# A change to a kernel

A Trainium2 kernel in raw Bass. Each change is traced through the code before it is run; then its result is given, and at the end why.

## The inputs

From the reference program:

~~~python
D_MODEL = 1024
BATCH = 1
SEQ = 128
DEPTH = 2
DEC_BATCH = 1
DEC_SEQ = 256
PAST_LEN = 128
GRID_W = 64
N_EVEN = (DEPTH + 1) // 2
N_ODD = DEPTH // 2
EPS = 1e-6
GLA_HEADS = 4
GLA_DK = D_MODEL // 16
GLA_DV = D_MODEL // 8
GLA_RANK = 16
GLA_CHUNK = 64
GLA_GATE_TAU = 16.0
GMLP_GROUPS = 4
GMLP_DIM = D_MODEL // 8
GMLP_CHUNK = 128
ATT_HEADS = 8
ATT_KV_HEADS = 2
HEAD_DIM = D_MODEL // ATT_HEADS
Q_BLOCK = 128
ROPE_THETA = 10000.0
MOE_GROUPS = 4
MOE_PER_GROUP = 8
N_EXPERTS = MOE_GROUPS * MOE_PER_GROUP
MOE_TOPK = 2
D_EXPERT = D_MODEL // 4
GLA_QK_W = GLA_HEADS * GLA_DK
GLA_V_W = GLA_HEADS * GLA_DV
GMLP_W = GMLP_GROUPS * GMLP_DIM
EVEN_SPLITS = (GLA_QK_W, 2 * GLA_QK_W, 2 * GLA_QK_W + GLA_V_W, 2 * GLA_QK_W + 2 * GLA_V_W,
               2 * GLA_QK_W + 2 * GLA_V_W + GLA_RANK, 2 * GLA_QK_W + 2 * GLA_V_W + 2 * GLA_RANK,
               2 * GLA_QK_W + 2 * GLA_V_W + 2 * GLA_RANK + GMLP_W)
EVEN_MIX = GLA_V_W + GMLP_W
ATT_Q_W = ATT_HEADS * HEAD_DIM
~~~

The reference program's inputs, by name, type and shape:

~~~text
x_prompt: float32 [1, 128, 1024]
x_sample: float32 [1, 256, 1024]
state_gla: float32 [1, 1, 2, 4, 64, 128]
cache_k: float32 [1, 1, 128, 2, 128]
cache_v: float32 [1, 1, 128, 2, 128]
c: float32 [1, 1024]
c_ctx: float32 [1024]
w_mod: float32 [2, 1024, 6144]
b_mod: float32 [2, 6144]
norm1_g: float32 [2, 1024]
norm2_g: float32 [2, 1024]
w_in_even: float32 [1, 1024, 2592]
w_gate_up: float32 [1, 2, 16, 256]
b_gate_up: float32 [1, 2, 256]
gla_norm_g: float32 [1, 128]
w_spatial: float32 [1, 4, 128, 128]
b_spatial: float32 [1, 4, 128]
w_out_even: float32 [1, 1024, 1024]
w_in_odd: float32 [1, 1024, 1536]
q_norm_g: float32 [1, 128]
k_norm_g: float32 [1, 128]
w_out_odd: float32 [1, 1024, 1024]
w_router_group: float32 [2, 1024, 4]
b_router_group: float32 [2, 4]
w_router_expert: float32 [2, 1024, 32]
b_router_expert: float32 [2, 32]
w_exp_gate: float32 [2, 32, 1024, 256]
w_exp_up: float32 [2, 32, 1024, 256]
w_exp_down: float32 [2, 32, 256, 1024]
final_norm_g: float32 [1024]
~~~

## The kernel

This version passes the check below. Parts that the changes do not touch are left out, as marked.

~~~python
from contextlib import ExitStack
import numpy as np
import concourse.bass as bass
from concourse import mybir
P = 128
D = 1024
KC = D // P
NB = 3
T = NB * P
EPS = 1e-6
COLS = 512
RING = 6
# ... lines 13 to 17 left out
ATT_HEADS, KV_HEADS, HD = 8, 2, 128
N_EXP, PER_GROUP, MOE_GROUPS = 32, 8, 4
F_EXP = D // 4
PAIRS = N_EXP // 2
# ... lines 22 to 31 left out
U32 = mybir.dt.uint32
# ... lines 33 to 35 left out
def shape_constants():
# ... lines 37 to 53 left out
    ang = np.concatenate([row, col], axis=-1)
    rope = np.stack([np.cos(ang), np.sin(ang)], axis=1).astype(np.float32)
    rope = np.ascontiguousarray(rope.reshape(2, P, 2, HD // 2).transpose(1, 0, 2, 3))
    return {
# ... lines 58 to 63 left out
        "k_dest": np.broadcast_to(1.0 + i[:, None, None] + (T * np.arange(2))[None, :, None] + (P * np.arange(NB))[None, None, :],
# ... lines 65 to 80 left out
MOD_BANKS = {"even": (4, 4), "gate": (7, 7), "norm_1": (4, 5), "router": (4, 5), "places": (4, 5), "norm_2": (2, 3), "attention": (2, 3), "norm_3": (6, 7)}
# ... lines 82 to 90 left out
def weight_chunks():
    def of(group):
        return [("mod", 2 * i + half) for i in mods(group) for half in range(2)]
    first = of("front") + [("even_in", 0), ("even_in", 1)]
    even = iter(of("even"))
    for step in EVEN_PLAN:
        if step == "part":
            first += [next(even), next(even)]
        elif step in ("g0", "vg0", "u0"):
            first.append(("even_in", {"g0": 2, "vg0": 3, "u0": 4}[step]))
    first += of("gate") + [("even_out", n) for n in range(2)] + of("norm_1") + of("router") + of("places")
    second = of("norm_2") + [("odd_in", n) for n in range(3)] + of("attention") + [("odd_out", n) for n in range(2)] + of("norm_3")
    return first, second
FIRST, SECOND = weight_chunks()
# ... lines 105 to 117 left out
def build(nc, d, outs):
    ctx = ExitStack()
    sems = {}
    def S(name):
        if name not in sems:
            sems[name] = ctx.enter_context(nc.semaphore(name))
        return sems[name]
    address = {}
    def sb(name, cols, dt=F32, parts=P):
        address[name] = (nc.sbuf_base + 31) // 32 * 32
        return ctx.enter_context(nc.sbuf_tensor(name, [parts, cols], dt))
    with ctx:
        ring = sb("ring", RING * 4096)
        x_t = sb("x", NB * D)
        h_t = sb("h", NB * D)
        ht_t = sb("ht", KC * T)
        gs_t = sb("shift_scale", 4 * D)
        gt_t = sb("gate_rows", 2 * D)
        ar = sb("arena", 11264)
        ident = sb("ident", P)
        before = sb("before", P)
        iota = sb("iota", P)
        masks = sb("masks", len(LEVELS) * P, U8)
        ones = sb("ones", P)
        pick = sb("pick", 4 + 2 * 32)
        mod_bias = sb("mod_bias", COLS, F32R, parts=64)
        pick_bias = sb("pick_bias", 2 * 32, F32R, parts=64)
        cond_t = sb("cond_silu", KC * 34)
        small = sb("small", 272)
# ... lines 147 to 153 stand in the diff
        GS = gs_t[:, :].rearrange("p (a s n) -> p a s n", a=2, s=2)
        GT = gt_t[:, :].rearrange("p (s n) -> p s n", s=2)
        RC = ring[:, :].rearrange("p (r k n) -> p r k n", r=RING, k=KC)
        RG = ring[:, :].rearrange("p (r e k n) -> p r e k n", r=RING, e=2, k=KC)
        RD = ring[:, :].rearrange("p (r e k n) -> p r e k n", r=RING, e=2, k=2)
        RS = ring[:, :].rearrange("p (r e n) -> p r e n", r=RING, e=2)
        def bank(b):
            return psum[:, b, :]
        def rounded(name, base, col, cols):
            t = nc.alloc_sbuf_tensor_at(name, [P, cols], F32R, offset=address[base] + 4 * col)
            return t[:, :]
        class View:
            def __init__(self, base):
                self.at, self.base = 0, base
            def __call__(self, cols, pattern=None, parts=P, **sizes):
                v = self.base[0:parts, self.at:self.at + cols]
                self.at += cols
# ... lines 171 to 179 left out
        q_ms, q_rs, q_rt = ([sm(12), sm(12), sm(6)] for _ in range(3))
# ... lines 181 to 183 left out
        mod_part = [vm(COLS) for _ in range(2)]
        front_row = [vm(COLS, parts=4) for _ in range(FRONT)]
        ve = View(ar)
        QK = ve(4 * T, "p (c t) -> p c t", c=4)
        BF = ve(2 * T, "p (c t) -> p c t", c=2)
        BB = ve(2 * T, "p (c t) -> p c t", c=2)
# ... lines 190 to 199 left out
        EX = [H[:, :, :].rearrange("p b n -> p (b n)")[:, i * 1536:(i + 1) * 1536].rearrange("p (c t) -> p c t", c=4) for i in range(2)]
        MASKS_F32 = SG.rearrange("p b n -> p (b n)")[:, 0:len(LEVELS) * P]
        vz = View(gs_t)
        Z = vz(4 * T, "p (c t) -> p c t", c=4)
        EZ = vz(4 * T, "p (c t) -> p c t", c=4)
        AT = vz(T, parts=32)
# ... lines 206 to 229 left out
        QT = H[:, :, :].rearrange("p b n -> p (b n)").rearrange("p (h t) -> p h t", h=8)
        vg_ = View(gs_t)
        PR = [PR0.rearrange("p (h n) -> p h n", h=4), vg_(1536, "p (h n) -> p h n", h=4)]
        PT = vg_(1536, "p (k n) -> p k n", k=3)
        OT = HT
# ... lines 235 to 247 stand in the diff
        g_tmp = vx(12, "p (b n) -> p b n", b=NB)
        e_mask = vx(NB * 32, "p (b n) -> p b n", b=NB)
        top_v = vx(NB * 8, "p (b n) -> p b n", b=NB)
        top_i = vx(NB * 8, "p (b n) -> p b n", b=NB)
        top_f = vx(NB * 2, "p (b n) -> p b n", b=NB)
        gates = vx(6, "p (j b) -> p j b", j=2)
        oh = [vx(NB * 32, "p (b n) -> p b n", b=NB) for _ in range(2)]
        oh_sum = vx(NB * 32, "p (b n) -> p b n", b=NB)
        cnt = vx(NB * 32, "p (b n) -> p b n", b=NB)
        pos = vx(6, "p (j b) -> p j b", j=2)
        i_a = vx(6)
        passed = vx(6 * (MAX_ROUNDS - 1), "p (i k) -> p i k", i=6)
# ... lines 260 to 273 stand in the diff
            if name == "mod":
                l, part = MODS[n // 2]
                c = 2 * part + n % 2
                return d["w_mod"][l].rearrange("(p k) n -> p k n", k=KC)[:, :, c * COLS:(c + 1) * COLS]
            if name == "even_in":
# ... lines 279 to 288 left out
        def rounds_of(eng, l):
            eng.wait_ge(S("rounds_ready"), l + 1)
            return eng.value_load(rounds[0:1, 0:1].bitcast(U32), min_val=0, max_val=MAX_ROUNDS - 1) + 1
# ... lines 292 to 307 left out
        def _(sp):
            def load_chunk(j):
                sp.dma_start(RC[:, slot_of(j)], col_src(j)).then_inc(S(f"chunk_in_{slot_of(j)}"), 16)
            def load_experts(l, a, first_expert, slot):
                w = d[("w_exp_gate", "w_exp_up", "w_exp_down")[a]][l].rearrange("e (p k) n -> p e (k n)", p=P)
                sp.dma_start(RS[:, slot], w[:, bass.ds(first_expert, 2), :]).then_inc(S(f"moe{l}_in_{slot}"), 16)
# ... lines 314 to 323 left out
            for j in range(1, len(FIRST)):
                if j == 4:
                    sp.dma_start(X[:, 0, :], d["x_prompt"][0]).then_inc(S("x_loaded"), 16)
                    sp.dma_start(X[:, 1:3, :], d["x_sample"][0].rearrange("(b p) n -> p b n", p=P)).then_inc(S("x_loaded"), 16)
# ... lines 328 to 330 left out
            def experts(l, before_first):
# ... lines 332 to 335 left out
                R = rounds_of(sp, l)
                with sp.Fori(1, R * (PAIRS // 2)) as i:
                    for u in range(2):
                        first_expert = sp.snap(((i * 2 + u) % PAIRS) * 2)
# ... lines 340 to 342 left out
                        sp.sem_inc(S("slots_freed"), 1)
# ... lines 344 to 346 left out
                        sp.sem_inc(S("slots_freed"), 1)
                        load_experts(l, 2, first_expert, 3 * u + 2)
                return R
            R = experts(0, lambda slot: used_up(sp, last_in(slot, len(FIRST))))
            sp.wait_ge(S("moe0_gate_up"), R * PAIRS - 1)
            for j in range(2):
                load_chunk(len(FIRST) + j)
            sp.wait_ge(S("moe0_down"), R * (2 * PAIRS) - 2)
            load_chunk(len(FIRST) + 2)
            sp.wait_ge(S("moe0_gate_up"), R * PAIRS)
            for j in range(3, 5):
                load_chunk(len(FIRST) + j)
            sp.wait_ge(S("moe0_down"), R * (2 * PAIRS))
# ... lines 360 to 365 left out
        def _(pool):
# ... lines 367 to 375 left out
            load(iota[:, :], d["k_iota"])
# ... lines 377 to 409 left out
            def store_rest(group):
                for i in mods(group):
                    pool.wait_ge(S("rest_row_ready"), i - FRONT + 1)
                    _, rows, gains = rest_buffers(i)
# ... lines 414 to 430 left out
            def experts(l):
# ... lines 432 to 436 left out
                pool.wait_ge(S("x_updated"), NB * u)
# ... lines 438 to 441 left out
                def M(name):
                    return S(f"moe{l}_{name}")
                def column(field, q, static):
                    return tab[:, field:field + 1, q:q + 1] if static else tab[:, field:field + 1, bass.ds(q, 1)]
                def one(v):
                    return v.rearrange("p (f o) -> p f o", o=1)
                def gather(q, v, static=False):
                    pool.tensor_copy(one(from_row[v][:, 0:1].bitcast(U32)), column(0, q, static)).then_inc(M("row_looked_up"), 1)
                    pool.wait_ge(M("row_looked_up"), q + 1)
                    pool.indirect_dma_start(XS[v], None, h_rows[l], bass.IndirectOffsetOnAxis(ap=from_row[v][:, 0:1].bitcast(U32), axis=0),
                                            bounds_check=T - 1, oob_is_err=False).then_inc(M(f"gathered_{v}"), 16)
# ... lines 453 to 474 stand in the diff
                    pool.wait_ge(M(f"gathered_{v}"), R * 128 + 16)
            experts(0)
            store_rest("norm_2")
            pool.wait_ge(S("x_updated"), NB * 2)
            load(CK, d["cache_k"][0, 0].rearrange("t g n -> t (g n)"), "odd_small")
            load(CV, d["cache_v"][0, 0].rearrange("t g n -> t (g n)"), "odd_small")
            load(ROPE, d["k_rope"], "odd_small")
            load(GQ, d["q_norm_g"][0].rearrange("(o n) -> o n", o=1).broadcast_to([P, P]), "odd_small")
# ... lines 483 to 494 left out
            load(GS[:, 0, 0, :], d["final_norm_g"].rearrange("(o n) -> o n", o=1).broadcast_to([P, D]), "rows_in")
            for b in range(NB):
                pool.wait_ge(S("h_ready"), NB * 4 + b + 1)
                dst = outs["y_prompt"][0] if b == 0 else outs["y_sample"][0, (b - 1) * P:b * P]
                pool.dma_start(dst, H[:, b, :]).then_inc(S("stored"), 16)
            pool.wait_ge(S("stored"), 16 * 9)
        @block.tensor
        def _(pe):
# ... lines 503 to 506 left out
            def turn(b, ready, count):
                pe.wait_ge(S(ready), count)
                for half in range(2):
                    for kk in range(4):
                        t = pe.transpose(psum[:, 2 * b + half, kk * P:(kk + 1) * P], H[:, b, 4 * half + kk:D:KC], ident[:, :])
# ... lines 512 to 515 left out
            def project(to, b, w, cols=COLS):
                for k in range(KC):
                    mm = pe.matmul(psum[:, to, 0:cols], HT[:, k, b * P:(b + 1) * P], w[:, k, :], start=(k == 0), stop=(k == KC - 1))
# ... lines 519 to 527 left out
            def mod_products(i):
                if i < FRONT:
                    to = i % 2
                    if i >= 2:
                        pe.wait_ge(S("mod_part_sb"), i - 1)
                else:
                    to, sum_bank = MOD_BANKS[group_of(i)]
                    pe.wait_ge(S("mod_part_sb"), i)
                    if (to == sum_bank or scaled(i - 1)) and i > FRONT:
                        pe.wait_ge(S("rest_row_ready"), i - FRONT)
                for half in range(2):
                    w = chunk("mod", 2 * i + half)
                    for r in range(2):
                        for j in range(4):
                            k = 4 * r + j
                            mm = pe.matmul(psum[32 * j:32 * j + 32, to, :], cond_silu[:, k, 2 - 2 * half:34 - 2 * half], w[:, k, :],
                                           start=(half == 0 and r == 0), stop=(half == 1 and r == 1))
                    mm.then_inc(S("mod_part_ps"), 1)
            def mod_sum(i):
# ... lines 547 to 550 left out
                if i < FRONT:
                    (to, gain_bank), parts = FRONT_BANKS[i], mod_part[i % 2]
                else:
                    gain_bank, to = MOD_BANKS[group_of(i)]
# ... lines 555 to 559 left out
                pe.matmul(psum[0:4, to, :], pick[:, 0:4], parts, start=True, stop=False)
                pe.matmul(psum[0:4, to, :], pick_bias[:, 2 * bias:2 * bias + 4], mod_bias[:, :], start=False, stop=True).then_inc(S("mod_sum_ps"), 1)
# ... lines 562 to 566 left out
            def spread(i):
                pe.wait_ge(S("front_row_ready"), i + 1)
                pe.wait_ge(S("consts"), 16 * 6)
                for r in range(4):
# ... lines 571 to 573 left out
                    pe.matmul(bank(6 + c % 2), ident[0:4, r:r + 1].broadcast_to([4, P]), front_row[i], start=True, stop=True).then_inc(S("spread_ps"), 1)
# ... lines 575 to 608 left out
            for j in range(4):
                pe.matmul(psum[:, j, 0:T], WGU[:, j * P:(j + 1) * P], AT[:, :], start=True, stop=True).then_inc(S("decay_ps"), 1)
# ... lines 611 to 613 left out
            def scores(n):
# ... lines 615 to 620 left out
                for r in range(2):
                    rows = slice(64 * r, 64 * r + 64)
                    for i in range(6):
                        b, c = divmod(i, 2)
# ... lines 625 to 653 left out
            for a in range(2):
                for j in range(2):
                    blk = j if a == 0 else 2 * j
                    for h in range(GLA_HEADS):
                        c, r = divmod(h, 2)
# ... lines 659 to 663 left out
            for b in range(NB):
                for h in range(GLA_HEADS):
                    c, r = divmod(h, 2)
                    to = psum[:, b, h * P:(h + 1) * P]
                    mm = pe.matmul(to, ATT[:, 6 * r + 2 * b + c, :], V[:, b, h * P:(h + 1) * P], start=True, stop=(b == 0))
                    if b > 0:
                        fwd = (S0 if b == 1 else S1)[:, 0, h, :]
                        bwd = (S1 if b == 1 else S0)[:, 1, h, :]
                        pe.matmul(to, E2[:, 0, c, (b - 1) * P:b * P], fwd, start=False, stop=False)
                        mm = pe.matmul(to, E2[:, 1, c, (b - 1) * P:b * P], bwd, start=False, stop=True)
                mm.then_inc(S("gla_out"), 1)
            pe.wait_ge(S("vg_normed"), 1)
            for g in range(GROUPS):
                pe.matmul(psum[:, 3 + g, 0:T], WST[:, g, :], VG[:, :, g * P:(g + 1) * P], start=True, stop=True).then_inc(S("spatial_ps"), 1)
# ... lines 678 to 682 left out
            def experts(l):
                u = 2 * l + 1
                def M(name):
                    return S(f"moe{l}_{name}")
# ... lines 687 to 713 left out
                for i in range(6):
                    mm = pe.matmul(psum[:, 6, 0:2 * PLACES], in_slot[:, i, :], in_pair[:, i], start=(i == 0), stop=(i == 5))
                mm.then_inc(S("table_ps"), 1)
                if l == 0:
                    mod_products(mods("places")[0])
                    mod_sum(mods("places")[0])
                def turn_rows(q, v, first=False):
                    pe.wait_ge(M(f"gathered_{v}"), 16 if first else (q - v) * 8 + 16)
                    for half in range(2):
# ... lines 723 to 728 stand in the diff
                    pe.wait_ge(M("x_sb"), q * 2 + 2)
                    if not first:
                        pe.wait_ge(M("hidden"), q)
                    for k in range(KC):
                        for e in range(2):
                            mm = pe.matmul(psum[64 * e:64 * e + 64, 2, :], XT[:, k, 64 * e:64 * e + 64], RG[:, 3 * v:3 * v + 2, e, k, :],
                                           start=(k == 0), stop=(k == KC - 1))
                    mm.then_inc(M("gate_up"), 1)
                    turn_rows(q + 1, 1 - v, first)
                    pe.wait_ge(M("hidden"), q + 1)
                    if not first:
                        pe.wait_ge(M("hidden_t"), q)
# ... lines 741 to 752 stand in the diff
                                mm = pe.matmul(psum[64 * e:64 * e + 64, 4 + n, :], HTS[v][:, k, 64 * e:64 * e + 64],
                                               RD[:, 3 * v + 2, e, k, n * 512:(n + 1) * 512], start=(k == 0), stop=(k == 1))
                        mm.then_inc(M("down"), 1)
                def landed(q, v):
                    return (q - v) * 8 + 16
                turn_rows(0, 0, first=True)
                pair(0, 0, first=True)
                pair(1, 1)
                R = rounds_of(pe, l)
# ... lines 762 to 767 stand in the diff
            w = chunk("odd_in", 1)
            for b in range(NB):
                project(1 + b, b, w).then_inc(S("odd_in_ps"), 1)
            w = chunk("odd_in", 2)
            for i in range(6):
                part, b = divmod(i, 3)
# ... lines 774 to 777 left out
                cols = slice(256 * part, 256 * part + 256)
                project((4 + i) % 8, b, w[:, :, cols], 256).then_inc(S("odd_in_ps"), 1)
# ... lines 780 to 789 left out
            def turn_heads(to, b, cols, heads):
                for h in range(heads):
                    t = pe.transpose(to[:, h * P:(h + 1) * P], QKV[:, b, cols + h * P:cols + (h + 1) * P], ident[:, :])
                return t
            for half in range(2):
# ... lines 795 to 797 left out
                for b in range(NB):
                    turn_heads(bank(3 * half + b), b, 512 * half, 4).then_inc(S("q_turned"), 1)
            pe.wait_ge(S("k_t_ready"), 1)
            pe.wait_ge(S("qk_normed"), 3)
            for b in range(NB):
                t = turn_heads(psum[:, 6 + b // 2, (b % 2) * 256:(b % 2) * 256 + 256], b, D, KV_HEADS)
                if b >= 1:
                    t.then_inc(S("k_turned"), 1)
            def att_scores(i):
                b, g = divmod(i, 2)
# ... lines 808 to 824 left out
            def att_values(i):
                b, g = divmod(i, 2)
# ... lines 827 to 830 left out
                for kb in range(blocks):
# ... lines 832 to 835 left out
                    mm = pe.matmul(bank(7), vals, PT[:, kb, :], start=(kb == 0), stop=(kb == blocks - 1))
# ... lines 837 to 851 left out
        def att_out(act, i):
            b, g = divmod(i, 2)
            act.wait_ge(S("probs_t_used"), i + 1)
            act.copy(OT[:, 4 * g:4 * g + 4, b * P:(b + 1) * P], bank(7).rearrange("p (h t) -> p h t", h=4)).then_inc(S("att_out_ready"), 1)
        @block.scalar
        def _(act):
# ... lines 858 to 860 left out
            def norm_squares(u):
                if u == 0:
                    act.wait_ge(S("x_loaded"), 32)
                for b in range(NB):
                    if u > 0:
                        act.wait_ge(S("x_updated"), NB * (u - 1) + b + 1)
# ... lines 867 to 872 left out
            def mod_part_copy(i):
                act.wait_ge(S("mod_part_ps"), 2 * i + 2)
                act.copy(rest_buffers(i)[0], bank(MOD_BANKS[group_of(i)][0])).then_inc(S("mod_part_sb"), 1)
            def mod_row_copy(i):
                part_bank, sum_bank = MOD_BANKS[group_of(i)]
                _, rows, gains = rest_buffers(i)
# ... lines 879 to 888 left out
            def ht_copies(u, both=True):
                for b in range(NB):
                    for half in range(2 if both else 1):
                        act.wait_ge(S("turned"), 6 * TURNS.index(u) + 2 * b + half + 1)
                        act.copy(HT[:, 4 * half:4 * half + 4, b * P:(b + 1) * P],
                                 bank(2 * b + half).rearrange("p (k t) -> p k t", k=4)).then_inc(S(("ht_top", "ht_low")[half]), 1)
# ... lines 895 to 897 left out
            def spread_copies():
                for c in range(8):
                    part, half, stream = c // 4, c // 2 % 2, c % 2
                    act.wait_ge(S("spread_ps"), c + 1)
                    act.copy(GS[:, part, stream, half * COLS:(half + 1) * COLS], bank(6 + c % 2)).then_inc(S("spread_sb"), 1)
            for i in range(FRONT):
# ... lines 904 to 906 left out
                act.copy(mod_part[i % 2], bank(i % 2)).then_inc(S("mod_part_sb"), 1)
# ... lines 908 to 913 left out
            for c in range(2):
                act.wait_ge(S("qk_ps"), c + 1)
                act.mul(QK[:, c, :], psum[:, c, 0:T], GLA_DK ** -0.5).then_inc(S("qk_ready"), 1)
            act.wait_ge(S("decay_in_ps"), 1)
            act.copy(AT, psum[0:32, 4, 0:T]).then_inc(S("decay_in_ready"), 1)
            def evacuate(name, dst, b):
                act.wait_ge(S(f"{name}_ps"), b + 1)
                act.copy(dst[:, b, :], bank(5 + b)).then_inc(S(f"{name}_ready"), 1)
            evacuate("v", V, 0)
            act.wait_ge(S("z_abs"), 1)
            act.activation(EZ, EZ, ACT.Exp, scale=-1.0).then_inc(S("z_logs"), 1)
# ... lines 925 to 929 left out
            def level_exp(n):
                act.wait_ge(S("decays_ready"), n)
                act.activation(EX[(n - 1) % 2], EX[(n - 1) % 2], ACT.Exp, scale=1.0 / GLA_TAU).then_inc(S("decays_exp"), 1)
# ... lines 933 to 951 left out
            act.activation(E2[:, 0], BF[:, :, P:T], ACT.Exp, scale=1.0 / GLA_TAU)
            act.activation(E2[:, 1], BB[:, :, P:T], ACT.Exp, scale=1.0 / GLA_TAU)
            act.activation(E2[:, 2:4], E2[:, 2:4], ACT.Exp, scale=1.0 / GLA_TAU)
            act.activation(dec_f.rearrange("p (c o) -> p c o", o=1), BF[:, :, 2 * P - 1:2 * P], ACT.Exp, scale=1.0 / GLA_TAU)
            act.activation(dec_b.rearrange("p (c o) -> p c o", o=1), BB[:, :, 2 * P:2 * P + 1], ACT.Exp, scale=1.0 / GLA_TAU).then_inc(S("to_end_exp"), 1)
# ... lines 957 to 969 left out
            def experts(l):
                u = 2 * l + 1
                def M(name):
                    return S(f"moe{l}_{name}")
# ... lines 974 to 977 left out
                act.dma_start(h_rows[l].rearrange("(b p) n -> p b n", p=P), H).then_inc(S("h_stored"), 16)
                act.wait_ge(S("logits_ps"), l + 1)
                act.wait_ge(S("router_in"), 16 * 4 * (l + 1))
                act.activation(LT, psum[0:36, 6, 0:T], ACT.Identity, bias=BR).then_inc(S("logits_t"), 1)
# ... lines 982 to 987 left out
                def x_copies(q, first=False):
                    for half in range(2):
                        act.wait_ge(M("x_ps"), q * 2 + half + 1)
                        if not first and half == 0:
                            act.wait_ge(M("gate_up"), q)
                        act.copy(XT[:, 4 * half:4 * half + 4, :], bank(half).rearrange("p (k s) -> p k s", k=4)).then_inc(M("x_sb"), 1)
                def pair(q, v, first=False, second=False):
                    act.wait_ge(M("gate_up"), q + 1)
                    if not first and not second:
# ... lines 997 to 1008 stand in the diff
                R = rounds_of(act, l)
# ... lines 1010 to 1020 stand in the diff
            mod_copies(mods("norm_2")[1:])
            ht_copies(2)
            for i in range(12):
                act.wait_ge(S("odd_in_ps"), i + 1)
                if i < 6:
                    n, b = divmod(i, 3)
                    act.copy(QKV[:, b, n * 512:(n + 1) * 512], bank((6 + i) % 8)).then_inc(S("qkv_ready"), 1)
# ... lines 1028 to 1030 left out
                part, b = divmod(i - 6, 3)
                act.copy(QKV[:, b, D + 256 * part:D + 256 * part + 256], psum[:, (4 + i - 6) % 8, 0:256]).then_inc(S("qkv_ready"), 1)
# ... lines 1033 to 1039 left out
            for i in range(6):
                half, b = divmod(i, 3)
                act.wait_ge(S("q_turned"), i + 1)
                act.copy(QT[:, 4 * half:4 * half + 4, b * P:(b + 1) * P],
                         bank(i).rearrange("p (h t) -> p h t", h=4)).then_inc(S("q_t_ready"), 1)
            act.wait_ge(S("k_turned"), 1)
            act.copy(KT[:, :, 0:3:2, :], bank(6).rearrange("p (b g t) -> p g b t", b=2, g=2)).then_inc(S("k_t_ready"), 1)
            act.wait_ge(S("k_turned"), 2)
            act.copy(KT[:, :, 3, :], psum[:, 7, 0:256].rearrange("p (g t) -> p g t", g=2)).then_inc(S("k_t_ready"), 1)
            for i in range(6):
# ... lines 1050 to 1052 left out
                for hh in range(4):
                    if hh % 2 == 0:
                        act.wait_ge(S("max_ready"), 2 * i + hh // 2 + 1)
                    a = act.activation(PR[i % 2][:, hh, 0:n], psum[:, hh, 0:n], ACT.Exp, bias=att_max[:, i, hh:hh + 1],
                                       scale=HD ** -0.5, accum_out=att_sum[:, i, hh:hh + 1])
# ... lines 1058 to 1065 left out
        def _(dve):
            links = [0]
            def link(ins):
                links[0] += 1
                ins.then_inc(S("dve_links"), 1)
                dve.wait_ge(S("dve_links"), links[0])
            def inverse_root(tag, v, y, t):
# ... lines 1073 to 1076 left out
                link(dve.scalar_tensor_tensor(y, t, 1.5, y, ALU.add, ALU.mult))
# ... lines 1078 to 1080 left out
            def norm_means(u):
                dve.wait_ge(S("squares"), u + 1)
                if u > 0:
                    dve.wait_ge(S("x_updated"), NB * u)
                dve.tensor_scalar(ms, ss, 1.0 / D, EPS, ALU.mult, ALU.add).then_inc(S("mean_squares"), 1)
            def norm_apply(u):
# ... lines 1087 to 1091 left out
                for b in range(NB):
                    s = min(b, 1)
                    gain = GS[:, 1, s, :] if u < 4 else GS[:, 0, 0, :]
                    a = dve.scalar_tensor_tensor(H[:, b, :], X[:, b, :], rs[:, b:b + 1], gain, ALU.mult, ALU.mult)
# ... lines 1096 to 1099 left out
                    dve.tensor_tensor(H[:, b, :], H[:, b, :], GS[:, 0, s, :], ALU.add).then_inc(S("h_ready"), 1)
            def ht_copies(u):
                for b in range(NB):
                    dve.wait_ge(S("turned"), 6 * TURNS.index(u) + 2 * b + 2)
                    dve.tensor_copy(HT[:, 4:8, b * P:(b + 1) * P], bank(2 * b + 1).rearrange("p (k t) -> p k t", k=4)).then_inc(S("ht_low"), 1)
            def update(u, ps, bank_of, buf):
                dve.wait_ge(S("gate_in"), 16 * (u + 1))
                for c in range(6):
                    n, b = divmod(c, 3)
                    cols = slice(n * 512, (n + 1) * 512)
                    dve.wait_ge(S(ps), c + 1)
                    link(dve.tensor_tensor(buf[c % 2], bank(bank_of(c)), GT[:, min(b, 1), cols], ALU.mult))
                    a = dve.tensor_tensor(X[:, b, cols], X[:, b, cols], buf[c % 2], ALU.add)
                    if n == 1:
                        a.then_inc(S("x_updated"), 1)
# ... lines 1115 to 1120 left out
            dve.tensor_tensor(mod_bias[32:64, :], bias_raw[32:64, :], mod_bias[32:64, :], ALU.subtract).then_inc(S("bias_ready"), 1)
# ... lines 1122 to 1136 left out
            for c in (2, 3):
                dve.wait_ge(S("qk_ps"), c + 1)
                dve.tensor_copy(QK[:, c, :], psum[:, c, 0:T]).then_inc(S("qk_ready"), 1)
            dve.wait_ge(S("sides_turned"), 1)
            dve.tensor_copy(WST.rearrange("p g t -> p (g t)"), bank(7)).then_inc(S("spatial_ready"), 1)
            for j in range(4):
                dve.wait_ge(S("decay_ps"), j + 1)
                dve.tensor_scalar(Z[:, j, :], psum[:, j, 0:T], b_gate[:, j:j + 1], None, ALU.add).then_inc(S("z_ready"), 1)
# ... lines 1145 to 1159 left out
            dve.tensor_tensor(to_b, blocks(BB)[:, :, 0:3:2, 0:1].broadcast_to([P, 2, 2, P]), blocks(BB)[:, :, 0:3:2, :], ALU.subtract).then_inc(S("sums_ready"), 1)
            def level_decays(n):
# ... lines 1162 to 1173 left out
                dve.tensor_tensor(ex[:, 2:4, :, 1, :], border_b, g[:, :, :, 1, :], ALU.subtract).then_inc(S("decays_ready"), 1)
# ... lines 1175 to 1202 left out
            for i in range(12):
                b, g = divmod(i, 4)
# ... lines 1205 to 1209 left out
            dve.tensor_scalar(ln_v.rearrange("p (i o) -> p i o", o=1), BN[:, :, 7:8], EPS, None, ALU.add).then_inc(S("mean_squares"), 1)
# ... lines 1211 to 1218 left out
            for a_ in range(2):
                for h in range(GLA_HEADS):
                    c, r = divmod(h, 2)
                    rows = slice(64 * r, 64 * r + 64)
                    dec = (dec_f, dec_b)[a_]
                    a = dve.scalar_tensor_tensor(S1[rows, a_, h, :], S0[rows, a_, h, :], dec[rows, c:c + 1],
                                                 psum[rows, 6 + a_, (2 + c) * P:(3 + c) * P], ALU.mult, ALU.add)
            a.then_inc(S("states_ready"), 1)
            inverse_root("ln", ln_v, ln_rs, ln_rt)
            for i in range(12):
                b, g = divmod(i, 4)
                v = VG[:, b, g * P:(g + 1) * P]
                a = dve.tensor_scalar(v, v, BN[:, i, 6:7], ln_rs[:, i:i + 1], ALU.subtract, ALU.mult)
# ... lines 1232 to 1239 left out
            link(dve.tensor_reduce(gla_ms, OSQ.rearrange("p (i v) -> p i v", v=P), AX.X, ALU.add))
            dve.tensor_scalar(gla_ms, gla_ms, 1.0 / GLA_DV, EPS, ALU.mult, ALU.add).then_inc(S("mean_squares"), 1)
# ... lines 1242 to 1245 left out
            dve.tensor_tensor(H[:, :, 0:512], O, SG, ALU.mult)
            dve.wait_ge(S("activated"), 2)
            for g in range(GROUPS):
                dve.wait_ge(S("spatial_ps"), g + 1)
                cols = slice(g * P, (g + 1) * P)
                a = dve.scalar_tensor_tensor(H[:, :, 512 + g * P:512 + (g + 1) * P], psum[:, 3 + g, 0:T].rearrange("p (b c) -> p b c", b=NB),
                                             b_spat[:, g:g + 1], U[:, :, cols], ALU.add, ALU.mult)
# ... lines 1253 to 1255 left out
            def experts(l):
                u = 2 * l + 1
                def M(name):
                    return S(f"moe{l}_{name}")
# ... lines 1260 to 1264 left out
                link(dve.tensor_reduce(g_max, LG[:, :, 0:4], AX.X, ALU.max))
                link(dve.tensor_tensor(g_tmp, LG[:, :, 0:4], wide(g_max, 4), ALU.is_equal))
                four = iota[:, 0:4].rearrange("p (o n) -> p o n", o=1).broadcast_to([P, NB, 4])
                link(dve.scalar_tensor_tensor(e_mask[:, :, 0:4], four, -8.0, g_tmp, ALU.add, ALU.mult))
                link(dve.tensor_reduce(g_idx, e_mask[:, :, 0:4], AX.X, ALU.min))
                link(dve.tensor_scalar(g_idx, g_idx, 8.0, None, ALU.add))
                link(dve.tensor_tensor(g_tmp, LG[:, :, 0:4], wide(g_max, 4), ALU.subtract))
# ... lines 1272 to 1274 left out
                of_group = iota[:, 0:MOE_GROUPS].rearrange("p (b g n) -> p b g n", b=1, n=1).broadcast_to(shape)
                link(dve.tensor_tensor(e_groups, of_token, of_group, ALU.is_equal))
                link(dve.tensor_scalar(e_mask, e_mask, BIG, -BIG, ALU.mult, ALU.add))
                link(dve.tensor_tensor(e_mask, e_mask, LG[:, :, 4:36], ALU.add))
# ... lines 1279 to 1281 left out
                for b in range(NB):
                    a = dve.max_index(top_i[:, b, :].bitcast(U32), top_v[:, b, :], e_mask[:, b, :])
                link(a)
                dve.tensor_tensor(top_f[:, :, 1:2], top_v[:, :, 1:2], top_v[:, :, 0:1], ALU.subtract).then_inc(S("router_sub"), 1)
                dve.wait_ge(S("router_exp"), l + 1)
                link(dve.tensor_reduce(g_sum, g_tmp, AX.X, ALU.add))
                link(dve.reciprocal(g_prob, g_sum))
                e1 = top_f[:, :, 0]
                link(dve.tensor_scalar(g_sum, e1, 1.0, None, ALU.add))
                link(dve.reciprocal(g_sum, g_sum))
                link(dve.tensor_tensor(gates[:, 0, :], g_sum, g_prob, ALU.mult))
                link(dve.tensor_tensor(gates[:, 1, :], gates[:, 0, :], e1, ALU.mult))
                link(dve.tensor_copy(top_f, top_i[:, :, 0:2].bitcast(U32)))
                link(dve.tensor_scalar(top_i.bitcast(U32), top_i.bitcast(U32), 1, None, ALU.logical_shift_right))
                all32 = iota32.rearrange("p (o n) -> p o n", o=1).broadcast_to([P, NB, 32])
# ... lines 1297 to 1302 stand in the diff
                link(dve.tensor_copy(cnt.rearrange("p b n -> p (b n)"), psum[:, 6, 0:96]))
                for j in range(2):
                    link(dve.tensor_tensor(oh[j], oh[j], cnt, ALU.mult))
                    link(dve.tensor_reduce(pos[:, j, :], oh[j], AX.X, ALU.add))
                p6 = pos.rearrange("p j b -> p (j b)")
                shape = [P, 6, MAX_ROUNDS - 1]
                after_round = iota[:, 1:MAX_ROUNDS].rearrange("p (i k) -> p i k", i=1).broadcast_to(shape)
                link(dve.scalar_tensor_tensor(passed, p6.rearrange("p (i k) -> p i k", k=1).broadcast_to(shape), 1.0 / HALF, after_round, ALU.mult, ALU.is_ge))
                link(dve.tensor_reduce(i_a, passed, AX.X, ALU.add))
                dve.scalar_tensor_tensor(slot_c, i_a, float(PAIRS), ef, ALU.mult, ALU.add)
                link(dve.scalar_tensor_tensor(slot_p, i_a, float(-HALF), p6, ALU.mult, ALU.add))
                link(dve.scalar_tensor_tensor(slot_p, odd, float(HALF), slot_p, ALU.mult, ALU.add))
                def along(v, n):
                    return v.rearrange("p (i n) -> p i n", n=1).broadcast_to([P, 6, n])
                def across(n):
                    return iota[:, 0:n].rearrange("p (i n) -> p i n", i=1).broadcast_to([P, 6, n])
                dve.tensor_tensor(in_slot, across(P), along(slot_p, P), ALU.is_equal)
                link(dve.tensor_tensor(in_pair[:, :, 0, :], across(PLACES), along(slot_c, PLACES), ALU.is_equal))
# ... lines 1321 to 1323 left out
                link(dve.tensor_reduce(n_max, psum[:, 7, 0:32], AX.X, ALU.max))
                link(dve.scalar_tensor_tensor(n_tmp, n_max.broadcast_to([P, MAX_ROUNDS - 1]), 1.0 / HALF, iota[:, 1:MAX_ROUNDS], ALU.mult, ALU.is_gt))
                link(dve.tensor_reduce(n_rounds, n_tmp, AX.X, ALU.add))
                dve.tensor_copy(rounds.bitcast(U32), n_rounds).then_inc(S("rounds_ready"), 1)
                dve.wait_ge(S("table_ps"), l + 1)
                found = psum[:, 6, 0:PLACES]
                dve.tensor_copy(tab[:, 2, :], psum[:, 6, PLACES:2 * PLACES])
                link(dve.tensor_scalar(tab_tmp, found, 0.0, NOWHERE, ALU.is_equal, ALU.mult))
# ... lines 1332 to 1337 stand in the diff
                        dve.wait_ge(M("hidden_ps"), q - 1)
                    dve.tensor_tensor(HID[v], SGM[v], psum[:, 2, 256:512], ALU.mult).then_inc(M("hidden"), 1)
                    dve.wait_ge(M("hidden_ps"), q + 1)
# ... lines 1341 to 1358 stand in the diff
            for n in range(3):
                heads_ = KV_HEADS if n == 2 else 4
                dve.wait_ge(S("qkv_ready"), NB * (n + 1))
                if n > 0:
# ... lines 1363 to 1368 left out
                link(dve.tensor_reduce(q_ms[n], SQ_QK[:, 0:NB * heads_ * HD].rearrange("p (i n) -> p i n", n=HD), AX.X, ALU.add))
                dve.tensor_scalar(q_ms[n], q_ms[n], 1.0 / HD, EPS, ALU.mult, ALU.add).then_inc(S("mean_squares"), 1)
# ... lines 1371 to 1382 left out
                dve.tensor_tensor(x1, t1, t2, ALU.subtract)
                dve.tensor_tensor(x2, t3, t4, ALU.add).then_inc(S("qk_normed"), 1)
            def score_max(i):
                for pair in range(2):
                    m = att_max[:, i, 2 * pair:2 * pair + 2]
                    dve.wait_ge(S("att_scores_ps"), 2 * i + pair + 1)
                    link(dve.tensor_reduce(m, psum[:, 2 * pair:2 * pair + 2, 0:P if i < 2 else 3 * P], AX.X, ALU.max))
# ... lines 1390 to 1414 left out
def kernel(**inputs):
# ... lines 1416 to 1420 left out
    d = {n[3:]: nc.dram_tensor(n, a.shape, mybir.dt.from_np(a.dtype), kind="ExternalInput").ap() for n, a in arrays.items()}
    outs = {n: nc.dram_tensor(f"out_{n}", s, F32, kind="ExternalOutput").ap() for n, s in _OUTS.items()}
# ... lines 1423 to 1425 left out
~~~

## The check

Each version is built for the chip and then run in the instruction-level simulator with its race detector on. The run must end, and the outputs must be finite and agree with the reference within bounds. A version can fail by a data race, a semaphore race, a deadlock, NaN or inf, wrong values, a read of memory that it has not written, or a refusal by the build. The simulator fills memory that was never written with NaN and refuses most reads of bytes that still belong to an earlier tile.

## Change 1, to the kernel above

~~~diff
--- before.py
+++ after.py
@@ -147,7 +147,6 @@
         psum = ctx.enter_context(nc.psum_tensor("psum", [P, 8, 512], F32))
         mod_rows = nc.dram_tensor("mod_rows", (2, 6, 2, D), F32, kind="Internal").ap()
         h_rows = [nc.dram_tensor(f"h_rows_{l}", (T, D), F32, kind="Internal").ap() for l in range(2)]
-        y_rows = [nc.dram_tensor(f"y_rows_{l}", (2 * T, D), F32, kind="Internal").ap() for l in range(2)]
         X = x_t[:, :].rearrange("p (b n) -> p b n", b=NB)
         H = h_t[:, :].rearrange("p (b n) -> p b n", b=NB)
         HT = ht_t[:, :].rearrange("p (k t) -> p k t", k=KC)
@@ -235,13 +234,17 @@
         vx = View(ar)
         XT = vx(KC * P, "p (k s) -> p k s", k=KC)
         XS = [vx(D) for _ in range(2)]
-        Y0 = vx(D)
+        Y_HI = rounded("y_top", "arena", vx.at, D)
+        in_slot = vx(D)[:, 0:6 * P].rearrange("p (i s) -> p i s", i=6)
         SGM = [vx(256) for _ in range(2)]
         HID = [vx(256) for _ in range(2)]
         HTS = [vx(256, "p (k s) -> p k s", k=2) for _ in range(2)]
         WR = vx(KC * 36, "p (k n) -> p k n", k=KC)
         BR = vx(8)[0:36, 0:1]
-        Y = [Y0, vx(D)]
+        Y_LO = rounded("y_low", "arena", vx.at, D)
+        vx(D)
+        to_token = [rounded(f"to_token_{v}", "arena", vx.at + v * T, T) for v in range(2)]
+        vx(2 * T)
         LT = vx(T, parts=36)
         LG = vx(NB * 36, "p (b n) -> p b n", b=NB)
         g_max, g_idx, g_sum, g_prob = vx(3), vx(3), vx(3), vx(3)
@@ -260,14 +263,14 @@
         ef, odd, slot_p, slot_c = vx(6), vx(6), vx(6), vx(6)
         n_max, n_rounds, n_tmp = vx(1), vx(1), vx(5)
         rounds = vx(1)
-        in_slot = vx(6 * P, "p (i s) -> p i s", i=6)
         in_pair = vx(12 * PLACES, "p (i f c) -> p i f c", i=6, f=2)
         tab_dst = vx(PLACES)
         tab_tmp = vx(PLACES)
         tab = vx(3 * PLACES, "p (f c) -> p f c", f=3)
         from_row = [vx(1) for _ in range(2)]
-        to_row = [vx(2) for _ in range(2)]
-        YS = [H, ht_t[:, :].rearrange("p (b n) -> p b n", b=NB)]
+        token = [vx(2) for _ in range(2)]
+        ACC = ht_t[:, :].rearrange("p (b n) -> p b n", b=NB)
+        UPD_M = [H[:, 0, :], H[:, 1, :]]
         iota32 = iota[:, 0:32]
         def col_src(j):
             name, n = CHUNKS[j]
@@ -453,22 +456,15 @@
                 def pair(q, v, static=False):
                     pool.wait_ge(M("x_ps"), q * 2 + 2)
                     gather(q + 2, v, static)
-                    if not static:
-                        pool.wait_ge(M(f"scattered_{v}"), (q - v) * 8)
-                    pool.tensor_copy(one(to_row[v][:, 0:1].bitcast(U32)), column(1, q, static)).then_inc(M("place_looked_up"), 1)
-                    pool.tensor_copy(one(to_row[v][:, 1:2]), column(2, q, static)).then_inc(M("place_looked_up"), 1)
-                    pool.wait_ge(M("place_looked_up"), q * 2 + 2)
-                    pool.wait_ge(M("y_sb"), q * 2 + 2)
-                    pool.indirect_dma_start(y_rows[l], bass.IndirectOffsetOnAxis(ap=to_row[v][:, 0:1].bitcast(U32), axis=0), Y[v], None,
-                                            bounds_check=2 * T - 1, oob_is_err=False).then_inc(M(f"scattered_{v}"), 16)
                 pool.wait_ge(S("table_ready"), l + 1)
                 pool.wait_ge(S("h_stored"), 16 * (l + 1))
                 for v in range(2):
+                    pool.memset(XS[v], 0.0).then_inc(M("rows_cleared"), 1)
+                pool.wait_ge(M("rows_cleared"), 2)
+                for v in range(2):
                     gather(v, v, static=True)
-                for v in range(2):
-                    pair(v, v, static=True)
                 R = rounds_of(pool, l)
-                with pool.Fori(1, R * (PAIRS // 2)) as i:
+                with pool.Fori(0, R * (PAIRS // 2)) as i:
                     for v in range(2):
                         pair(i * 2 + v, v)
                 for v in range(2):
@@ -723,6 +719,18 @@
                         for kk in range(4):
                             t = pe.transpose(psum[:, half, kk * P:(kk + 1) * P], XS[v][:, 4 * half + kk:D:KC], ident[:, :])
                         t.then_inc(M("x_ps"), 1)
+                def combine(q, v):
+                    pe.wait_ge(M("y_top"), q * 2 + 2)
+                    pe.wait_ge(M("y_low"), q * 2 + 2)
+                    pe.wait_ge(M("to_token"), q * 3 + 3)
+                    for c in range(6):
+                        b, n = divmod(c, 2)
+                        to = bank((6, 7, 4, 5, 6, 7)[c])
+                        if c >= 4:
+                            pe.wait_ge(M("added"), q * 6 + c - 3)
+                        cols = slice(n * 512, (n + 1) * 512)
+                        pe.matmul(to, to_token[v][:, b * P:(b + 1) * P], Y_HI[:, cols], start=True, stop=False)
+                        pe.matmul(to, to_token[v][:, b * P:(b + 1) * P], Y_LO[:, cols], start=False, stop=True).then_inc(M("back_ps"), 1)
                 def pair(q, v, first=False):
                     for a in range(2):
                         pe.wait_ge(M(f"in_{3 * v + a}"), landed(q, v))
@@ -741,12 +749,14 @@
                     for k in range(2):
                         t = pe.transpose(psum[:, 3, k * P:(k + 1) * P], HID[v][:, k:256:2], ident[:, :])
                     t.then_inc(M("hidden_ps"), 1)
+                    if not first:
+                        combine(q - 1, 1 - v)
                     pe.wait_ge(M("hidden_t"), q + 1)
                     pe.wait_ge(M(f"in_{3 * v + 2}"), landed(q, v))
                     if first and l == 0:
                         pe.wait_ge(S("rest_row_ready"), mods("places")[0] - FRONT + 1)
                     if not first:
-                        pe.wait_ge(M("y_sb"), q * 2)
+                        pe.wait_ge(M("added"), q * 6 - 2)
                     for n in range(2):
                         for k in range(2):
                             for e in range(2):
@@ -762,6 +772,7 @@
                 with pe.Fori(1, R * (PAIRS // 2)) as i:
                     for v in range(2):
                         pair(i * 2 + v, v)
+                combine(R * PAIRS - 1, 1)
             experts(0)
             mod_group("norm_2")
             turn_and_project(2, "h_ready", [NB * 2 + b + 1 for b in range(NB)], chunk("odd_in", 0), "odd_in_ps")
@@ -997,12 +1008,12 @@
                         act.wait_ge(M("hidden"), q - 1)
                     act.activation(SGM[v], psum[:, 2, 0:256], ACT.Silu).then_inc(M("gated"), 1)
                     x_copies(q + 1)
-                    act.wait_ge(M("place_looked_up"), q * 2 + 2)
-                    if not first and not second:
-                        act.wait_ge(M(f"scattered_{v}"), (q - v) * 8)
+                    act.wait_ge(M("token_looked_up"), q * 2 + 2)
                     for n in range(2):
                         act.wait_ge(M("down"), q * 2 + n + 1)
-                        act.activation(Y[v][:, n * 512:(n + 1) * 512], bank(4 + n), ACT.Copy, scale=to_row[v][:, 1:2]).then_inc(M("y_sb"), 1)
+                        if not first and n == 0:
+                            act.wait_ge(M("back_ps"), q * 6)
+                        act.activation(Y_HI[:, n * 512:(n + 1) * 512], bank(4 + n), ACT.Copy, scale=token[v][:, 1:2]).then_inc(M("y_top"), 1)
                 x_copies(0, first=True)
                 pair(0, 0, first=True)
                 pair(1, 1, second=True)
@@ -1010,11 +1021,6 @@
                 with act.Fori(1, R * (PAIRS // 2)) as i:
                     for v in range(2):
                         pair(i * 2 + v, v)
-                for v in range(2):
-                    act.wait_ge(M(f"scattered_{v}"), R * 128)
-                for b in range(NB):
-                    for j in range(2):
-                        act.dma_start(YS[j][:, b, :], y_rows[l][(NB * j + b) * P:(NB * j + b + 1) * P]).then_inc(M(f"y_back_{b}"), 16)
             experts(0)
             mod_copies(mods("norm_2")[:1])
             norm(2)
@@ -1297,6 +1303,7 @@
                 for j in range(2):
                     link(dve.tensor_tensor(oh[j], all32, top_f[:, :, j:j + 1].broadcast_to([P, NB, 32]), ALU.is_equal))
                 dve.tensor_tensor(oh_sum, oh[0], oh[1], ALU.add).then_inc(S("chosen"), 1)
+                link(dve.memset(ht_t[:, :], 0.0))
                 link(dve.tensor_copy(ef.rearrange("p (j b) -> p b j", j=2), top_i[:, :, 0:2].bitcast(U32)))
                 link(dve.scalar_tensor_tensor(odd.rearrange("p (j b) -> p b j", j=2), ef.rearrange("p (j b) -> p b j", j=2), -2.0, top_f, ALU.mult, ALU.add))
                 dve.wait_ge(S("counts_ps"), 2 * l + 1)
@@ -1332,6 +1339,41 @@
                 link(dve.scalar_tensor_tensor(tab[:, 1, :], found, -1.0, tab_tmp, ALU.add, ALU.add))
                 link(dve.tensor_scalar(tab_tmp, tab[:, 1, :], float(T), float(-T), ALU.is_ge, ALU.mult))
                 dve.tensor_tensor(tab[:, 0, :], tab[:, 1, :], tab_tmp, ALU.add).then_inc(S("table_ready"), 1)
+                def add_back(q, first=False):
+                    for c in range(6):
+                        b, n = divmod(c, 2)
+                        dve.wait_ge(M("back_ps"), q * 6 + c + 1)
+                        if not first and c == 0:
+                            dve.wait_ge(M("added"), q * 6)
+                        acc = ACC[:, b, n * 512:(n + 1) * 512]
+                        dve.tensor_tensor(acc, acc, bank((6, 7, 4, 5, 6, 7)[c]), ALU.add).then_inc(M("added"), 1)
+                def column(field, q, static):
+                    return tab[:, field:field + 1, q:q + 1] if static else tab[:, field:field + 1, bass.ds(q, 1)]
+                def one(v):
+                    return v.rearrange("p (f o) -> p f o", o=1)
+                def lookup(q, v, first=False, second=False):
+                    static = first or second
+                    if not static:
+                        dve.wait_ge(M("back_ps"), q * 6 - 6)
+                        dve.wait_ge(M("y_top"), q * 2 - 2)
+                        dve.wait_ge(M("y_low"), q * 2 - 2)
+                    dve.tensor_copy(one(token[v][:, 0:1]), column(0, q, static)).then_inc(M("token_looked_up"), 1)
+                    dve.tensor_copy(one(token[v][:, 1:2]), column(2, q, static)).then_inc(M("token_looked_up"), 1)
+                    dve.wait_ge(M("token_looked_up"), q * 2 + 2)
+                    for b in range(NB):
+                        dve.tensor_scalar(to_token[v][:, b * P:(b + 1) * P], iota[:, :], float(b * P), token[v][:, 0:1],
+                                          ALU.add, ALU.is_equal).then_inc(M("to_token"), 1)
+                def split(q, v):
+                    for n in range(2):
+                        cols = slice(n * 512, (n + 1) * 512)
+                        dve.wait_ge(M("y_top"), q * 2 + n + 1)
+                        dve.scalar_tensor_tensor(Y_LO[:, cols], bank(4 + n), token[v][:, 1:2], Y_HI[:, cols], ALU.mult, ALU.subtract).then_inc(M("y_low"), 1)
+                def pair(q, v, first=False, second=False):
+                    lookup(q, v, first, second)
+                    hidden(q, v, first, second)
+                    if not first:
+                        add_back(q - 1, second)
+                    split(q, v)
                 def hidden(q, v, first=False, second=False):
                     dve.wait_ge(M("gated"), q + 1)
                     if not first and not second:
@@ -1341,18 +1383,20 @@
                     if not first and not second:
                         dve.wait_ge(M("down"), q * 2 - 2)
                     dve.tensor_copy(HTS[v].rearrange("p k s -> p (k s)"), psum[:, 3, 0:256]).then_inc(M("hidden_t"), 1)
-                hidden(0, 0, first=True)
-                hidden(1, 1, second=True)
+                dve.wait_ge(S("table_ready"), l + 1)
+                pair(0, 0, first=True)
+                pair(1, 1, second=True)
                 R = rounds_of(dve, l)
                 with dve.Fori(1, R * (PAIRS // 2)) as i:
                     for v in range(2):
-                        hidden(i * 2 + v, v)
+                        pair(i * 2 + v, v)
+                add_back(R * PAIRS - 1)
+                dve.wait_ge(M("added"), R * (PAIRS * 6))
                 dve.wait_ge(S("gate_in"), 16 * (u + 1))
+                dve.wait_ge(S("h_stored"), 16 * (l + 1))
                 for b in range(NB):
-                    dve.wait_ge(M(f"y_back_{b}"), 32)
-                    link(dve.tensor_tensor(YS[0][:, b, :], YS[0][:, b, :], YS[1][:, b, :], ALU.add))
-                    link(dve.tensor_tensor(YS[0][:, b, :], YS[0][:, b, :], GT[:, min(b, 1), :], ALU.mult))
-                    dve.tensor_tensor(X[:, b, :], X[:, b, :], YS[0][:, b, :], ALU.add).then_inc(S("x_updated"), 1)
+                    link(dve.tensor_tensor(UPD_M[b % 2], ACC[:, b, :], GT[:, min(b, 1), :], ALU.mult))
+                    dve.tensor_tensor(X[:, b, :], X[:, b, :], UPD_M[b % 2], ALU.add).then_inc(S("x_updated"), 1)
             experts(0)
             norm(2)
             dve.wait_ge(S("odd_small"), 16 * 5)
~~~

### Trace

1. Hunks in order.
- `y_rows` DRAM goes.
- Arena: `Y_HI` and `in_slot` share the old `Y0` columns. `Y_LO` takes the old second `Y`, and `to_token` takes 2*384 columns.
- Tail: `in_slot` leaves, `to_row` becomes `token`, `ACC` is all of `ht_t`, and `UPD_M` is two blocks of `H`.
- Pool: the scatter goes, `XS` gets a memset, and the loop starts at 0.
- PE: `combine` uses banks 6, 7, 4, 5, 6, 7 and increments `back_ps`.
- ACT: writes `Y_HI`, increments `y_top`; the tail DMAs go.
- DVE: zeroes `ht_t`, then runs `lookup`, `split`, `add_back` and the update through `UPD_M`.

2. Space. The arena loses 6*128 = 768 columns of `in_slot` and gains 2*384 = 768 for `to_token`. The two 1024-column Y areas remain, so growth is zero. Per layer seven semaphores go (`place_looked_up`, two `scattered`, `y_sb`, three `y_back`) and seven come, so that count is also unchanged.

3. Does `in_slot` collide with `Y_HI`? DVE writes `in_slot` and PE reads it in the `table_ps` matmuls. ACT first writes `Y_HI` after `down`, which PE issues later, and TensorE matmuls complete in program order. Within the expert phase this closes. Layer 1 rewrites `in_slot` after layer 0's last `back_ps` has fed `x_updated`. `rest_buffers` is left out, so an overlap with it cannot be tested.

4. Pool. The loop now covers q = 0 to 16R-1. At q=0 it waits `x_ps` 2, then gathers column 2 into `XS[0]`; at q=16R-1 it gathers column 16R+1, the same last column as before. `row_looked_up` reaches q+3 at gather q+2, matching the wait. `from_row[v]` is overwritten only after `x_ps`, and PE's transpose had waited for `gathered_v`, so the earlier indirect DMA is done with the index. The memset increments `rows_cleared` twice and Pool waits 2 before the first DMA. Final counts `R * 128 + 16` agree: 8R+1 gathers per slot.

5. Can an empty place put NaN in the new product? Rows skipped by the bounds check hold zeros or older gathered rows, all finite. The gate column `tab[:, 2, :]` is a sum of products, 0 there, and a `NOWHERE` token equals no entry of 0 to 383. Finite times zero closes it.

6. The lookup. `tab[:, 0, :]` subtracts T where the place is at least T, giving the token b*128+p. `to_token` compares `iota + b*P` with it. `psum[token, n]` becomes the sum over slots of `to_token[slot, token] * Y[slot, n]`. The down product leaves slot 64e+s on partition 64e+s, the partition of `tab` and `token`. Indexing is right. `Y_HI + Y_LO` restores most of the precision lost by rounding to F32R. Both matmul operands are F32R, written as such by their producers.

7. First trips. DVE `lookup(0)` raises `token_looked_up` to 2 and `to_token` to 3. `hidden(0)` follows, then `split(0)` waits `y_top` 1 and 2. PE sends `down` without an `added` wait, ACT writes `Y_HI`, and DVE writes `Y_LO`. At q=1 PE emits the hidden transposes before `combine(0)`, so DVE can finish `hidden(1)` and reach `add_back(0)`. `combine(0)` waits `y_top` 2, `y_low` 2, `to_token` 3. Chunks 0 to 3 go to banks 6, 7, 4, 5; chunks 4 and 5 wait `added` 1 and 2. PE then waits `added` 1*6-2 = 4 before `down(1)`: banks 4 and 5 have been added. ACT waits `back_ps` 6 before overwriting `Y_HI`. No circle appears.

8. A middle trip, q=5. `lookup(5,1)` waits `back_ps` 24 (combines 0 to 3), `y_top` 8 and `y_low` 8 (pairs 0 to 3). So `token[1]` and `to_token[1]`, last used by pair 3, are free. `add_back(4)` waits `back_ps` 25, then `added` 24, then `back_ps` 26 to 30. `split(5)` comes after `back_ps` 30, so `Y_LO` is no longer read. `down(5)` waits `added` 28, chunks 0 to 3 of pair 4.

9. Do banks 6 and 7 collide between consecutive combines? `combine(5)` writes bank 6 first without its own `added` wait. It does wait `y_low` 12, which DVE raises in `split(5)`, behind all six adds of `add_back(4)`. The Trainium skill's PSUM page says the VectorE queue is strict FIFO, and those adds have read their banks before split's later writes complete. Bank 6 of the table and bank 7 of the counts are read by DVE before its first split. ACT and DVE meet on bank 4+n only in order: DVE's split follows ACT through `y_top`, and ACT's next read follows DVE's split and adds through `added` and `down`. The bank rule of the same page is kept.

10. Last trip. PE's tail `combine(16R-1, 1)` waits `y_top` 32R; DVE's tail `add_back` raises `added` to 96R, equal to `R * (PAIRS * 6)`. `mod_group("norm_2")` uses banks 2 and 3, whose readers PE has already waited for through `hidden` and `hidden_t`. The other banks are reused behind `h_ready`, which follows `x_updated`.

11. `ht_t`. The size 8*384 = 3*1024 agrees. The memset comes after the router has read the logits, hence after PE's logits product read `HT`; it is linked before any add. `ACC` chunks of consecutive pairs are ordered by the `added` wait. The next printed `HT` writes follow `turned`, hence `h_ready`, after the last `ACC` read.

12. `UPD_M` lies in `H`. Is `H` still being stored? `h_stored` 16*(l+1) is awaited first. Block b=2 reuses `H[:, 0, :]` after `x_updated` was already raised for b=0. ACT's `norm_squares` starts its block 0 on that count. If its elementwise output were `H[:, 0, :]`, it would meet DVE's block-2 write. The output line is in 867 to 872, left out, so this is an open risk rather than a finding. Within DVE, block 2's multiply follows block 0's add by several instructions with linked waits between them; that reuse closes.

13. Removed waits. The `scattered` waits inside the pairs protected `Y` and `to_row`; `back_ps`, `y_top` and `y_low` replace them. The `y_back` waits protected loads that are gone. Each new counter has one incrementing engine, so no wait can be met by a different engine's increments.

14. Forecast: the printed lines order every new buffer and bank, and the counts agree on first, middle and last trips. The riskiest new printed access is the reuse of banks 6 and 7 by the next `combine`, closed by `pe.wait_ge(M("y_low"), q * 2 + 2)` behind `add_back`. What remains is the reuse of `H[:, 0, :]` against an unseen output of the squares, which would be a data race. A pass is the more likely result.

Verdict before the run: it passes the check (chance of passing: 62 in 100).

### Result

The version failed with a data race.

~~~text
RaceCondition: Single-core race (core 0)
WRITE(h) without proper synchronization with prior op WRITE(h) which is DVE instruction #490, but this WRITE is only synchronized with DVE instructions through #487.
Prior Instruction I-3751 : DVE TensorTensor out=[dt.float32@h_set:[[3072, 128], [1, 1024]]] in=[dt.float32@ht_set+2048:[[3072, 128], [1, 1024]], dt.float32@gate_rows_set+1024:[[2048, 128], [1, 1024]]] op=AluOpType.mult  update:S[dve_links]++1
Current Instruction I-2816 : ACT Activation wait:S[x_updated]>=4 out=[dt.float32@h_set:[[3072, 128], [1, 1024]], dt.float32@small_set:[[272, 128], [1, 1]]] in=[dt.float32@x_set:[[3072, 128], [1, 1024]], 0, 1, 0] func=ActivationFunctionType.Square 
~~~

## Trying a fix

Step 12 found it. Prior I-3751, DVE #490, reads `ht_set+2048` and `gate_rows_set+1024`, so it is block 2's multiply into `H[:, 0, :]`. ACT's Square I-2816 writes there after `x_updated` >= 4, covering DVE only through #487. Each block needs its own `H` block, as before the change.

~~~diff
--- before.py
+++ after.py
@@ -271,5 +271,5 @@
         token = [vx(2) for _ in range(2)]
         ACC = ht_t[:, :].rearrange("p (b n) -> p b n", b=NB)
-        UPD_M = [H[:, 0, :], H[:, 1, :]]
+        UPD_M = [H[:, b, :] for b in range(NB)]
         iota32 = iota[:, 0:32]
         def col_src(j):
@@ -1396,6 +1396,6 @@
                 dve.wait_ge(S("h_stored"), 16 * (l + 1))
                 for b in range(NB):
-                    link(dve.tensor_tensor(UPD_M[b % 2], ACC[:, b, :], GT[:, min(b, 1), :], ALU.mult))
-                    dve.tensor_tensor(X[:, b, :], X[:, b, :], UPD_M[b % 2], ALU.add).then_inc(S("x_updated"), 1)
+                    link(dve.tensor_tensor(UPD_M[b], ACC[:, b, :], GT[:, min(b, 1), :], ALU.mult))
+                    dve.tensor_tensor(X[:, b, :], X[:, b, :], UPD_M[b], ALU.add).then_inc(S("x_updated"), 1)
             experts(0)
             norm(2)
~~~

Block 2's product moves to `H[:, 2, :]`, so block 0 is free once `x_updated` reaches 4; layer 1 gains the same order. The passing kernel multiplied into these same blocks and signalled the same counts. The `h_stored` wait covers all of `H`, and no space or semaphore count changes. The remaining risk is a fault in layer 1 or in the values that the stopped run had not reached, which seems smaller than the evidence for a pass. Chance of passing: 84 in 100.

The patched version passed the check.

The pass confirms that a separate block of `H` for each b removes the reported race and that no further fault shows in this check; the patched version was not run on a chip. The patch cures the fault, adding no wait and giving up no part of the change. "Each block needs its own `H` block" is too strong: block 2 needed only scratch that no other engine or DMA may still read or write until block 2's add has read it. No other printed rotation shows this slip.

## Why change 1 failed

Engines run in parallel unless a semaphore orders them, as the Trainium skill's architecture page says. Before the change, `YS[0][:, b, :]` kept each block's scratch apart, so an increment of `x_updated` released nothing that DVE's update loop would write again.

A chip has the same unordered writes. Corrupt X needs Square's value to land between the multiply and the add that reads `UPD_M[0]`, so harm there depends on timing (not run).

The trace in hindsight. Step 12 found the fault but left it as an open risk. Its close, on the reuse within DVE, holds, though only block 1's multiply and add, with one linked wait, lie between. It described the exact pair of the message, and step 14 still forecast a pass. Step 14's "the printed lines order every new buffer and bank" was false for `UPD_M[0]`, whose reuse by block 2 no printed wait orders against ACT's Square of block 0. The squares' output line is not printed, but the printed `act.wait_ge(S("x_updated"), NB * (u - 1) + b + 1)` shows release per block, and `H` is what the next norm fills. The removed code used a separate block of `H` for each b. `UPD_M[b % 2]` drops that protection, and no step made this comparison.

Step 2's seven semaphores out and seven in per layer recounts correctly: `rows_cleared`, `token_looked_up`, `to_token`, `y_top`, `y_low`, `back_ps`, `added`.

To carry over. When a change rotates scratch through fewer buffers than there are blocks, and each block's semaphore releases another engine, check whether that engine may read or write the scratch after the release with nothing that orders its access against the rotation's next use of it.
